# A change to a kernel

A Trainium2 kernel in raw Bass. Each change is traced through the code before it is run; then its result is given, and at the end why.

## The inputs

From the reference program:

~~~python
D_MODEL = 1024
BATCH = 1
SEQ = 256
DEPTH = 1
D_MIX = D_MODEL
HEAD_DIM = 64
D_ATTN = D_MIX // 2
N_Q_HEADS = D_ATTN // HEAD_DIM
N_KV_HEADS = 2
Q_PER_KV = N_Q_HEADS // N_KV_HEADS
WINDOW = 128
BLOCK = WINDOW
D_SSM = D_MIX - D_ATTN
SSM_GROUP = 16
N_SSM_GROUPS = D_SSM // SSM_GROUP
STATE = 64
D_KV = N_KV_HEADS * HEAD_DIM
D_IN = D_ATTN + 2 * D_KV + D_SSM
D_FF = ((8 * D_MODEL // 3 + 127) // 128) * 128
N_MOD = 9
EPS = 1e-6
DEPTH_2 = 2
RMS_EPS = 1e-6
D_FF_2 = 2816
MACARON_WEIGHT = 0.5
N_EVEN = (DEPTH_2 + 1) // 2
N_ODD = DEPTH_2 // 2
POOL_WIDTH = D_MODEL // 2
POOL_GROUPS = 4
POOL_GROUP_DIM = POOL_WIDTH // POOL_GROUPS
POOL_WINDOWS = (2, 4, 8, 16)
HYENA_WIDTH = D_MODEL // 2
HYENA_ORDER = 2
HYENA_SHORT_CONV = 3
HYENA_POS_DIM = 33
HYENA_FILTER_HIDDEN = 64
HYENA_FAST_DECAY_PCT = 0.3
HYENA_SLOW_DECAY_PCT = 1.5
HYENA_DECAY_TARGET = 1e-2
EVEN_IN_WIDTH = POOL_WIDTH + (HYENA_ORDER + 1) * HYENA_WIDTH
EVEN_OUT_WIDTH = POOL_WIDTH + HYENA_WIDTH
def setup_inputs(seed=0):
    out = dict(first_inputs(seed))
    for name, value in second_inputs(seed + 1).items():
        if name != "x":
            out[name + "_2"] = value
    return out
def setup_inputs(seed=0):
    import zlib
    import numpy as np
    out = dict(_drawn_inputs(seed))
    spreads = {}
    factors = {'g_pre_ff1': 3.622,
     'g_post_ff1': 4.798,
     'ssm_a_re': 8.0,
     'ssm_log_step': 2.886,
     'ssm_b_re': 3.159,
     'ssm_b_im': 3.277,
     'ssm_c_re': 3.066,
     'ssm_c_im': 3.217,
     'ssm_b_glu': 8.0,
     'g_attn_out': 2.694,
     'g_ssm_out': 3.086,
     'g_pre_ff2': 3.872,
     'g_post_ff2': 5.959,
     'pool_scale_2': 3.084,
     'mla_q_norm_g_2': 8.0,
     'mla_kv_norm_g_2': 8.0}
    for name, (base, spread) in spreads.items():
        noise = np.random.default_rng([zlib.crc32(name.encode()), seed]).standard_normal(out[name].shape)
        drawn = base * np.exp(spread * noise) if base else spread * noise
        out[name] = __import__('jax').numpy.asarray(drawn.astype(out[name].dtype))
    for name, factor in factors.items():
        out[name] = (out[name] * factor).astype(out[name].dtype)
    return out
~~~

## The kernel

This version passes the check below. Parts that the changes do not touch are left out, as marked.

~~~python
import math
from contextlib import ExitStack
import numpy as np
import concourse.bass as bass
from concourse import mybir
F32 = mybir.dt.float32
F32R = mybir.dt.float32r
I32 = mybir.dt.int32
ALU = mybir.AluOpType
ACT = mybir.ActivationFunctionType
AX = mybir.AxisListType
P = 128
D = 1024
KT = D // P
SEQ = 256
MT = SEQ // P
# ... lines 17 to 20 left out
EPS = 1e-6
HEADS, HD = 8, 64
# ... lines 23 to 29 left out
STAGES = [("ffn", 0), ("mix1", 0), ("ffn", 1), ("ffn", 2), ("mix2", 0), ("ffn", 3),
          ("ffn", 4), ("mix3", 0), ("ffn", 5)]
SIZE = {"ffn": FFN_PANELS, "mix1": MIX1_PANELS, "mix2": MIX2_PANELS, "mix3": MIX3_PANELS}
FIRST = {}
# ... lines 34 to 37 left out
COLS = {}
# ... lines 39 to 53 left out
def build_program(nc, panels, ada, cols, rows, sinks, ssm_mats, tables, pool_mats, rope, near,
                  pool_w, decay, mlp_w, feats, x_in, out, spectrum, last_stage):
    ctx = ExitStack()
    with ctx:
        def sb(name, shape, dt=F32):
            return ctx.enter_context(nc.sbuf_tensor(name, shape, dt))
        def sem(name):
            return ctx.enter_context(nc.semaphore(name))
        X = sb("X", [P, MT, D])
# ... lines 63 to 65 left out
        h_hi = sb("h_hi", [P, KT, SEQ], F32R)
        h_lo = sb("h_lo", [P, KT, SEQ], F32R)
        f_hi = sb("f_hi", [P, 2, SEQ], F32R)
        f_lo = sb("f_lo", [P, 2, SEQ], F32R)
        C = sb("C", [P, N_COLS])
        ident = sb("ident", [P, P])
        ones = sb("ones", [P, P])
        mods = sb("mods", [P, 6, KT])
        pre_scale = sb("pre_scale", [P, 3, KT])
        stat = sb("stat", [P, 64])
        par = sb("par", [P, 20, 16])
        ARENA = 26112
        arena = sb("arena", [P, ARENA])
        def region(at, *shape):
            size = int(np.prod(shape))
            assert at + size <= ARENA, (at, shape)
            v = arena[:, at:at + size]
            if len(shape) == 2:
                return v.rearrange("p (a b) -> p a b", b=shape[1])
# ... lines 85 to 92 stand in the diff
        gate_rows = region(11264, 3, D)
        ssm_raw = region(11264, 4, 256)
        rot_tmp = region(11264, 16, 128)
        b_rows = region(13312, 2, 512)
# ... lines 97 to 99 left out
        ffn_buf = region(25088, 4, SEQ)
        def col(name, i=0, n=1):
            at, _ = COLS[name]
            return C[:, at + i:at + i + n]
        bank = [ctx.enter_context(nc.psum_tensor(f"bank{i}", [P, 512], F32)) for i in range(8)]
# ... lines 105 to 108 left out
        panel_used = sem("panel_used")
        ada_used = sem("ada_used")
        act_order = sem("act_order")
        dve_order = sem("dve_order")
        pool_order = sem("pool_order")
        class Order:
            def __init__(self, eng, s):
                self.eng, self.s, self.n = eng, s, 0
            def __call__(self, ins):
                self.n += 1
                ins.then_inc(self.s, 1)
                self.eng.wait_ge(self.s, self.n)
        def then(eng, ins, s, value):
            ins.then_inc(s, 1)
            eng.wait_ge(s, value)
        def split_hi(act, g0, i=0):
            slot = g0 % RING
            act.wait_ge(raw_loaded[slot], 16 * (g0 // RING + 1) + 16 * i)
            if g0 >= RING:
                act.wait_ge(panel_used, g0 - (RING - 1) + RING * i)
            act.activation(w_hi[:, slot, :], raw[:, slot, :], ACT.Copy).then_inc(hi_ready, 1)
        def split_lo(dve, g0, i=0):
            slot = g0 % RING
            dve.wait_ge(hi_ready, g0 + 1 + RING * i)
            dve.tensor_tensor(w_lo[:, slot, :], raw[:, slot, :], w_hi[:, slot, :].bitcast(F32),
                              ALU.subtract).then_inc(lo_ready, 1)
# ... lines 135 to 139 left out
                split_lo(dve, g)
        def product3(pe, out_ap, wh, wl, xh, xl, start, stop, weights_move=False):
            last = None
            for n, (w, x) in enumerate(((wh, xh), (wh, xl), (wl, xh))):
# ... lines 144 to 155 stand in the diff
                mm.then_inc(panel_used, 1)
            return mm
        def token_product(pe, g0, xh, xl, start, stop, i=0):
            slot = g0 % RING
            pe.wait_ge(lo_ready, g0 + 1 + RING * i)
            mm = None
            for m in range(MT):
                t = slice(m * P, (m + 1) * P)
                for n in range(2):
# ... lines 165 to 246 stand in the diff
        f_lo_done = sem("f_lo_done")
        def ffn_pe(pe, n):
            base, s0 = FIRST[("ffn", n)], FT * n
            def up(f, i=0):
# ... lines 251 to 257 stand in the diff
                g = base + (3 * FT - 1 if stop else 3 * f + 4)
                token_product(pe, g, f_hi[:, f % 2, :], f_lo[:, f % 2, :], start, stop, i)
            def tiles(lo, hi):
                with pe.Fori(lo, hi) as i:
                    up(2, i)
# ... lines 263 to 273 left out
            else:
                tiles(0, FT // 2 - 1)
            down(FT - 1, stop=True)
        def ffn_act(act, n):
            base, s0 = FIRST[("ffn", n)], FT * n
            def hidden(f, i=0):
                act.wait_ge(panel_used, base + (3 * f + 1 if f else 2) + RING * i)
                act.activation(ffn_buf[:, f % 2, :], bank[4 + f % 2][:, 0:SEQ],
                               ACT.Silu).then_inc(silu_done, 1)
                act.wait_ge(hidden_done, s0 + f + 1 + 2 * i)
                act.activation(f_hi[:, f % 2, :], ffn_buf[:, 2 + f % 2, :],
                               ACT.Copy).then_inc(f_hi_done, 1)
            def tiles(lo, hi):
                with act.Fori(lo, hi) as i:
# ... lines 288 to 305 left out
        def ffn_dve(dve, n):
            base, s0 = FIRST[("ffn", n)], FT * n
            def hidden(f, i=0):
                dve.wait_ge(silu_done, s0 + f + 1 + 2 * i)
                if s0 + f >= 2:
                    dve.wait_ge(f_lo_done, s0 + f - 1 + 2 * i)
                dve.tensor_tensor(ffn_buf[:, 2 + f % 2, :], ffn_buf[:, f % 2, :],
                                  bank[4 + f % 2][:, SEQ:2 * SEQ], ALU.mult).then_inc(hidden_done, 1)
                dve.wait_ge(f_hi_done, s0 + f + 1 + 2 * i)
                dve.tensor_tensor(f_lo[:, f % 2, :], ffn_buf[:, 2 + f % 2, :],
                                  f_hi[:, f % 2, :].bitcast(F32), ALU.subtract).then_inc(f_lo_done, 1)
            def tiles(lo, hi, with_ada=False):
                with dve.Fori(lo, hi) as i:
                    for f in (2, 3):
# ... lines 320 to 334 left out
            for f in (FT - 2, FT - 1):
                dve_panels(dve, base + 3 * f + 2, 3)
                hidden(f)
# ... lines 338 to 376 stand in the diff
        const_ready = sem("const_ready")
        column_sums = sem("column_sums")
        mods_done = sem("mods_done")
# ... lines 380 to 382 left out
        c_act = stat[:, 16:16 + KT]
        def ada_add(dve, chunk, k, i=0):
# ... lines 385 to 388 left out
            src = ada_ring[:, slot, :]
# ... lines 390 to 393 left out
            else:
                dve.tensor_scalar(dst, src, c_act[:, 0:1], None, ALU.mult).then_inc(ada_used, 1)
        def sum_columns(pe, part, at):
            mm = None
            for k in range(KT):
                mm = pe.matmul(bank[7][:, at + k:at + k + 1], part[:, k * P:(k + 1) * P],
# ... lines 400 to 721 left out
        NEGMAX, SUMS, SINK, RDEN = range(4)
# ... lines 723 to 757 left out
        root_done = sem("root_done")
        M1 = FIRST[("mix1", 0)]
        def m1_projection_pe(pe):
# ... lines 761 to 767 stand in the diff
            b = bank[4 + head % 2]
            if head >= 2:
                pe.wait_ge(sc_biased, head - 1)
# ... lines 771 to 773 left out
        def attention_values_pe(pe, head):
# ... lines 775 to 778 left out
            for c in range(3):
                tr = pe.transpose(b[:, c * P:(c + 1) * P], scores[:, head, c * P:(c + 1) * P], ident[:, :])
            tr.then_inc(p_in_psum, 1)
# ... lines 782 to 791 left out
        def input_pe(pe, s):
# ... lines 793 to 795 left out
            for part in range(2):
                mm = pe.matmul(bank[2 + s % 2][:, part * SEQ:(part + 1) * SEQ], b_turned[r, part, q, :],
                               u_t[r, q, :], start=True, stop=True)
            mm.then_inc(bu_done, 1)
        def output_pe(pe, s):
# ... lines 801 to 803 left out
            for n, (part, term) in enumerate(((0, 0), (2, 1), (2, 2), (1, 3))):
                mm = pe.matmul(o, c_rows[:, part, s, :], rot_out[:, s % 2, term, :], start=n == 0,
                               stop=n == 3)
            mm.then_inc(y_done, 1)
        def mix1_pe(pe):
            m1_projection_pe(pe)
            pe.wait_ge(m1_evac, 10)
            for m in range(MT):
                tr = pe.transpose(bank[4][:, m * P:(m + 1) * P], v_t[:, m * P:(m + 1) * P], ident[:, :])
            tr.then_inc(v_turned, 1)
# ... lines 814 to 836 left out
            for n in range(4):
                slot_at = M1 + 10 + n // 2
                pe.wait_ge(lo_ready, slot_at + 1)
                mm = channel_product(pe, bank[2 + n // 2][:, (n % 2) * SEQ:(n % 2 + 1) * SEQ], slot_at,
                                     k_tiles=4, at=(n % 2) * 512, k0=4, used=n % 2 == 1)
# ... lines 842 to 845 left out
            for k in range(KT):
                pe.wait_ge(m_lo, k // 2 + 1)
                token_product(pe, M1 + 12 + k, h_hi[:, k, :], h_lo[:, k, :], k == 0, k == KT - 1)
        def turn_attention_pe(pe):
            pe.wait_ge(attn_scaled, 2)
            for k in range(4):
                for m in range(MT):
                    tr = pe.transpose(bank[4 + k // 2][:, (k % 2) * SEQ + m * P:(k % 2) * SEQ + m * P + P],
                                      attn[:, m, k * P:(k + 1) * P], ident[:, :])
                if k % 2:
                    tr.then_inc(attn_turned, 1)
        def mix1_act(act, order):
            for j in range(10):
                split_hi(act, M1 + 3 + j)
                act.wait_ge(panel_used, M1 + j + 1)
                src = bank[4 + j % 2][:, 0:SEQ]
                if j < 4:
                    ins = act.activation(u_t[:, j, :], src, ACT.Copy)
                elif j < 8:
                    ins = act.activation(q_t[:, j - 4, :], src, ACT.Copy, scale=HD ** -0.5)
                else:
                    ins = act.activation(k_t if j == 8 else v_t, src, ACT.Copy)
                ins.then_inc(m1_evac, 1)
            act_panels(act, M1 + 13, 3)
            act.wait_ge(v_turned, 1)
            act.activation(v_tok[:, :, :].rearrange("p m c -> p (m c)"), bank[4][:, 0:SEQ],
                           ACT.Copy).then_inc(v_ready, 1)
            act.wait_ge(sc_max, 3)
            order(act.activation(m1_small[:, SINK, :], m1_small[:, SINK, :], ACT.Exp))
            for head in range(8):
                for b, c in ((0, slice(0, P)), (1, slice(P, 3 * P))):
                    i = 2 * head + b
                    act.activation(scores[:, head, c], scores[:, head, c], ACT.Exp,
                                   bias=m1_small[:, NEGMAX, i:i + 1],
                                   accum_out=m1_small[:, SUMS, i:i + 1]).then_inc(sc_exp, 1)
            for head in range(8):
# ... lines 882 to 884 left out
                act.activation(p_turned[:, head % 2, :], bank[4 + head % 2][:, 0:384],
                               ACT.Copy).then_inc(p_evac, 1)
            for m in range(MT):
                act.wait_ge(attn_done, m + 1)
                act.activation(region(1024 * m, 512), attn[:, m, :], ACT.Square,
                               accum_out=stat[:, 32 + m:33 + m]).then_inc(attn_squares, 1)
            for k in range(4):
                act.wait_ge(attn_turned, k // 2 + 1)
                act.activation(h32[:, k, :], bank[4 + k // 2][:, (k % 2) * SEQ:(k % 2 + 1) * SEQ],
                               ACT.Copy, scale=col("g_attn", k)).then_inc(m_evac, 1)
            for b in range(2):
                act.wait_ge(m_evac, 2 * b + 2)
                act.activation(h_hi[:, 2 * b:2 * b + 2, :], h32[:, 2 * b:2 * b + 2, :],
                               ACT.Copy).then_inc(m_hi, 1)
            for b in range(2):
# ... lines 900 to 902 left out
                act.activation(h_hi[:, 4 + 2 * b:6 + 2 * b, :], y32[:, r, :], ACT.Copy).then_inc(y_hi, 1)
            for n in range(4):
                act.wait_ge(panel_used, M1 + 11 + n // 2)
                act.activation(gate_in[:, n, :], bank[2 + n // 2][:, (n % 2) * SEQ:(n % 2 + 1) * SEQ],
                               ACT.Sigmoid, bias=col("b_glu", n)).then_inc(sig_done, 1)
            act_panels(act, M1 + 16, 2)
            for n in range(4):
# ... lines 910 to 912 left out
                act.activation(y_squares[:, n % 2, :], gate_in[:, n, :], ACT.Square).then_inc(gsq_done, 1)
            act.wait_ge(gsum_done, 4)
            order(act.activation(rms_row, bank[4][:, 0:SEQ], ACT.Copy, scale=1.0 / 512, bias=EPS))
            act.activation(rms_row, rms_row, ACT.Sqrt).then_inc(root_done, 1)
            for b in range(2, 4):
                act.wait_ge(m_evac, 2 * b + 2)
                act.activation(h_hi[:, 2 * b:2 * b + 2, :], h32[:, 2 * b:2 * b + 2, :],
                               ACT.Copy).then_inc(m_hi, 1)
            act_panels(act, M1 + 18, 5)
# ... lines 922 to 928 stand in the diff
                if s >= 2:
                    pool.wait_ge(y_done, s - 1)
                z = rot_in[:, 1, :, :]
# ... lines 932 to 935 left out
                if s == 13:
                    for m in range(MT):
                        pool.wait_ge(attn_squares, m + 1)
                        ss = stat[:, 32 + m:33 + m]
                        order(pool.tensor_scalar(ss, ss, 1.0 / 512, EPS, ALU.mult, ALU.add))
                        pool.tensor_tensor(ss, ss, stat[:, MINUS_HALF:MINUS_HALF + 1],
                                           ALU.pow).then_inc(attn_rstd, 1)
# ... lines 943 to 960 left out
        def mix1_dve(dve, order):
# ... lines 962 to 964 left out
            def bias(head):
# ... lines 966 to 973 left out
            def maxima():
# ... lines 975 to 979 left out
                for b in range(2):
                    dve.tensor_tensor(sx[:, :, b], sink_row, mx[:, :, b], ALU.subtract).then_inc(sc_max, 1)
# ... lines 982 to 1078 left out
        def mix2_loads(pool):
            pool.wait_ge(x_done, 12)
# ... lines 1081 to 1087 left out
        def forward_pe(pe, first_bank, o):
            pe.wait_ge(z_evac, MT * (o + 1))
            for f in range(2):
                for s in range(2):
                    for m in range(MT):
                        mm = pe.matmul(bank[first_bank + 2 * f + s][:, :],
                                       forward[:, s, m, f * P:(f + 1) * P], z_tok[:, m, :],
                                       start=m == 0, stop=m == MT - 1)
                    mm.then_inc(z_spectrum, 1)
        def inverse_pe(pe, o):
            pe.wait_ge(spectra_product, 4 * o + 4)
            for c in range(4):
                for f in range(2):
                    for s in range(2):
                        mm = pe.matmul(bank[6 + c // 2][:, (c % 2) * SEQ:(c % 2 + 1) * SEQ],
                                       product[:, 2 * f + s, c * P:(c + 1) * P], inverse[:, s, f, :],
                                       start=f + s == 0, stop=f + s == 2)
                mm.then_inc(z_back, 1)
        def turn_z_pe(pe, first_bank):
            for m in range(MT):
                for c in range(4):
                    tr = pe.transpose(bank[first_bank + m][:, c * P:(c + 1) * P],
                                      conv[:, c, m * P:(m + 1) * P], ident[:, :])
                tr.then_inc(z_turned, 1)
        def mix2_pe(pe):
            for j in range(4):
                g = M2 + j
# ... lines 1115 to 1120 stand in the diff
                                      h_hi[:, k, t], h_lo[:, k, t], k == 0, k == KT - 1,
                                      weights_move=True)
                mm.then_inc(panel_used, 1)
            def parts(lo, hi):
                for j in range(lo, hi):
                    if j >= 2:
                        pe.wait_ge(conv_done, j - 1)
                    channel_product(pe, bank[4 + j % 2][:, 0:SEQ], M2 + 4 + j)
# ... lines 1129 to 1131 left out
            for g in range(4):
                for m in range(MT):
                    mm = pe.matmul(bank[6 + g // 2][:, (g % 2) * SEQ:(g % 2 + 1) * SEQ],
                                   a_tok[:, m, g * P:(g + 1) * P], averages[:, MT * g + m, :],
                                   start=m == 0, stop=m == MT - 1)
                if g % 2:
                    mm.then_inc(averages_done, 1)
# ... lines 1139 to 1141 left out
            for g in range(4):
                if g % 2 == 0:
                    pe.wait_ge(averages_evac, g // 2 + 1)
                mm = pe.matmul(bank[6 + g // 2][:, (g % 2) * SEQ:(g % 2 + 1) * SEQ], pool_ws[:, g, :],
                               averaged[:, g, :], start=True, stop=True)
                if g % 2:
                    mm.then_inc(grouped_done, 1)
# ... lines 1149 to 1161 left out
        def mix2_act(act, order):
            def centre(j):
                act.wait_ge(panel_used, M2 + 5 + j)
                tile = (j + 8) % 12
                act.activation(conv[:, j, :], bank[4 + j % 2][:, 0:SEQ], ACT.Identity,
                               scale=col("conv_w", 12 + tile),
                               bias=col("conv_b", tile)).then_inc(conv_centre, 1)
            def evac_z(first_bank, n):
                for m in range(MT):
                    act.wait_ge(z_turned, n + m + 1)
                    act.activation(z_tok[:, m, :], bank[first_bank + m][:, :], ACT.Copy).then_inc(z_evac, 1)
            def high(b):
                r = slice(2 * b, 2 * b + 2)
                act.activation(h_hi[:, r, :], h32[:, r, :], ACT.Copy).then_inc(m2_hi, 1)
# ... lines 1176 to 1300 left out
        M3 = FIRST[("mix3", 0)]
        def mix3_loads(pool):
            pool.wait_ge(x_done, 20)
# ... lines 1304 to 1310 stand in the diff
                               latent_sq[:, n, :], start=n != 1, stop=n != 0)
            mm.then_inc(latent_sums, 1)
            pe.wait_ge(latent_lo, 1)
            for n in range(8):
                channel_product(pe, bank[4 + n // 2][:, SEQ * (n % 2):SEQ * (n % 2) + SEQ],
                                M3 + 4 + n // 4, k_tiles=2, at=256 * (n % 4), used=n % 4 == 3)
            pe.wait_ge(k_rope_done, 1)
            for n in range(8):
                channel_product(pe, bank[n // 2][:, SEQ * (n % 2):SEQ * (n % 2) + SEQ],
                                M3 + 6 + n // 4, k_tiles=2, at=256 * (n % 4), used=n % 4 == 3)
            for n in range(8):
                if n % 2 == 0:
                    pe.wait_ge(q_evac, n // 2 + 1)
                channel_product(pe, bank[4 + n // 2][:, SEQ * (n % 2):SEQ * (n % 2) + SEQ],
                                M3 + 8, k_tiles=1, at=P * n, k0=2, used=n == 7)
            pe.wait_ge(q_rope_read, 1)
            token_product(pe, M3 + 9, h_hi[:, 2, :], h_lo[:, 2, :], True, True)
            def score(h):
                if h >= 2:
                    pe.wait_ge(soft_exp, 2 * h - 2)
                for m in range(MT):
                    mm = pe.matmul(bank[4 + h % 2][:, SEQ * m:SEQ * m + SEQ],
                                   q_rows[0:QK, h, P * m:P * m + P], k_rows[0:QK, h, :],
                                   start=True, stop=True)
                mm.then_inc(scored, 1)
            def turn(h):
# ... lines 1337 to 1339 left out
                for m in range(MT):
                    for c in range(MT):
                        tr = pe.transpose(bank[6 + h % 2][:, SEQ * c + P * m:SEQ * c + P * m + P],
                                          probs[:, h % 2, SEQ * m + P * c:SEQ * m + P * c + P], ident[:, :])
                tr.then_inc(probs_turned, 1)
            def weigh(h):
                pe.wait_ge(probs_evac, h + 1)
                for m in range(MT):
                    for c in range(MT):
                        mm = pe.matmul(bank[2 * m + h // 8][:, 64 * (h % 8):64 * (h % 8) + 64],
                                       probs_by_key[:, h % 2, SEQ * c + P * m:SEQ * c + P * m + P],
                                       values[:, c, 64 * h:64 * h + 64], start=c == 0, stop=c == 1)
                mm.then_inc(head_done, 1)
# ... lines 1353 to 1364 left out
            for b in range(4):
                pe.wait_ge(divided, 2 + b // 2 * 2)
                for j in range(2):
                    for m in range(MT):
                        tr = pe.transpose(bank[4 + b][:, j * SEQ + m * P:j * SEQ + (m + 1) * P],
                                          attended[:, m, (2 * b + j) * P:(2 * b + j + 1) * P], ident[:, :])
                tr.then_inc(attended_turned, 1)
# ... lines 1372 to 1379 left out
        def mix3_act(act, order):
            act_panels(act, M3 + 3, 3)
            act.wait_ge(panel_used, M3 + 2)
            act.activation(latent_sq[:, 0:2, :].rearrange("p t q -> p (t q)"), bank[0][:, :],
                           ACT.Square).then_inc(latent_squares, 1)
            act.wait_ge(panel_used, M3 + 3)
# ... lines 1386 to 1427 left out
        def mix3_dve(dve, order):
# ... lines 1429 to 1462 left out
            dve.wait_ge(panel_used, M3 + 9)
            for b in range(2, 4):
                for odd in range(2):
                    ins = dve.tensor_copy(by_head(k_rows, b, odd), of_bank(b, odd))
                    if odd:
                        ins.then_inc(kv_dve, 1)
                    else:
                        order(ins)
            dve.wait_ge(panel_used, M3 + 10)
# ... lines 1472 to 1502 left out
            for b in range(4):
                dve.wait_ge(m3_hi, b + 1)
                r = slice(2 * b, 2 * b + 2)
                dve.tensor_tensor(h_lo[:, r, :].rearrange("p k t -> p (k t)"), bank[4 + b][:, :],
                                  h_hi[:, r, :].bitcast(F32).rearrange("p k t -> p (k t)"),
                                  ALU.subtract).then_inc(m3_lo, 1)
            dve_panels(dve, M3 + 16, 5)
# ... lines 1510 to 1517 stand in the diff
                slot = g0 % RING
                if g0 >= RING:
                    sp.wait_ge(lo_ready, g0 - (RING - 1) + RING * i)
                sp.dma_start(raw[:, slot, :], panels[g0 + RING * i]).then_inc(raw_loaded[slot], 16)
# ... lines 1522 to 1527 left out
            sp.dma_start(X[:, :, :], x_in.rearrange("(m p) d -> p m d", p=P)).then_inc(x_loaded, 16)
# ... lines 1529 to 1547 left out
        def _(pool):
            order = Order(pool, pool_order)
            pool.memset(ones[:, :], 1.0).then_inc(const_ready, 1)
            pool.memset(stat[:, MINUS_HALF - 1:MINUS_HALF + 1], -0.5).then_inc(const_ready, 1)
# ... lines 1552 to 1556 left out
            for at, (kind, n) in enumerate(stages):
                if kind == "mix1":
                    mix1_pool(pool, order)
                if at < 3:
                    add_pool(pool, at, order)
                norm_pool(pool, at + 1, order)
                if at == 2:
                    mix2_loads(pool)
                if at == 4:
                    mix3_loads(pool)
# ... lines 1567 to 1574 stand in the diff
            order = Order(act, act_order)
            act.dma_start(ident[:, :], tables[0]).then_inc(small_loaded, 16)
            act.dma_start(feat_t, feats).then_inc(spec_loaded, 16)
# ... lines 1578 to 1604 left out
        def _(dve):
            order = Order(dve, dve_order)
            ada_next = iter(range(16))
            def spare():
                a = next(ada_next, None)
                if a is not None:
# ... lines 1611 to 1615 left out
                spare()
            spectrum_dve(dve, order, spare)
            for _ in range(16):
# ... lines 1619 to 1625 stand in the diff
                    if n == 0:
                        ada_rest_dve(dve, order)
                elif kind == "mix1":
                    mix1_dve(dve, order)
                elif kind == "mix2":
# ... lines 1631 to 1646 stand in the diff
            pe.wait_ge(small_loaded, 32)
            spectrum_pe(pe)
            ada_first_pe(pe)
            norm_pe(pe, 0)
            for at, (kind, n) in enumerate(stages):
                if kind == "ffn":
                    ffn_pe(pe, n)
                elif kind == "mix1":
                    mix1_pe(pe)
                elif kind == "mix2":
# ... lines 1657 to 1661 left out
def stream_of_panels(a):
# ... lines 1663 to 1667 left out
    def ffn(gate, up, down):
        g, u, d = columns(gate), columns(up), down.reshape(FT, P, D)
        order = [g[0], u[0]]
# ... lines 1671 to 1699 left out
    for kind, n in STAGES:
# ... lines 1701 to 1733 left out
        hi = np.clip(t - w // 2 + w, 0, SEQ)
# ... lines 1735 to 1785 left out
    result = run_bass_kernel_spmd(nc, [arrays], core_ids=[0])
    return result.results[0]["out"].reshape(1, SEQ, D)
~~~

## The check

Each version is built for the chip and then run in the instruction-level simulator with its race detector on. The run must end, and the outputs must be finite and agree with the reference within bounds. A version can fail by a data race, a semaphore race, a deadlock, NaN or inf, wrong values, a read of memory that it has not written, or a refusal by the build. The simulator fills memory that was never written with NaN and refuses most reads of bytes that still belong to an earlier tile. The race detector takes semaphore waits and drains, with what follows from them, as order. Queue order serves between TensorE's matmuls and transposes, except in the row-tile case below; on another engine it does not order a compute instruction's write after an earlier compute instruction's read, whatever the distance. It also counts as data races, when nothing orders them, two engines on one PSUM bank and 32-partition quadrant, reads included; two matmuls from different row tiles of one tiling mode into one bank and quadrant; and two Pool instructions in which different Q7 cores both read or both write the same 16 partitions, the cores being counted from each operand's start partition. A wait on an engine's compute instruction covers its earlier compute instructions. Most reads of SBUF or PSUM bytes last written under another tensor's name are refused, padding included.

## Change 1, to the kernel above

~~~diff
--- before.py
+++ after.py
@@ -85,8 +85,9 @@
             if len(shape) == 3:
                 return v.rearrange("p (a b c) -> p a b c", b=shape[1], c=shape[2])
             return v
-        xhat = region(0, MT, D)
+        gated_sum = region(0, MT, D)
         h32 = region(2048, KT, SEQ)
+        squares = region(2048, 4, 512)
         acc = region(0, 7, D)
         acc0 = region(4096, 2, D)
         ada_ring = region(7168, ADA_RING, D)
@@ -144,12 +145,14 @@
                 a, b = (x, w) if weights_move else (w, x)
                 last = pe.matmul(out_ap, a, b, start=start and n == 0, stop=stop and n == 2)
             return last
-        def channel_product(pe, out_ap, g0, i=0, k_tiles=KT, at=0, k0=0, used=True):
+        def channel_product(pe, out_ap, g0, i=0, k_tiles=KT, at=0, k0=0, used=True, norm=None):
             slot = g0 % RING
             pe.wait_ge(lo_ready, g0 + 1 + RING * i)
             mm = None
             for k in range(k_tiles):
                 w = slice(at + k * P, at + (k + 1) * P)
+                if norm is not None:
+                    pe.wait_ge(h_lo_done, KT * norm + k + 1)
                 mm = product3(pe, out_ap, w_hi[:, slot, w], w_lo[:, slot, w], h_hi[:, k0 + k, :],
                               h_lo[:, k0 + k, :], k == 0, k == k_tiles - 1)
             if used:
@@ -165,82 +168,82 @@
                     w = slice(n * 512, (n + 1) * 512)
                     mm = product3(pe, bank[2 * m + n][:, :], w_hi[:, slot, w], w_lo[:, slot, w],
                                   xh[:, t], xl[:, t], start, stop, weights_move=True)
+                    if stop and 2 * m + n < 3:
+                        mm.then_inc(result_ready, 1)
             mm.then_inc(panel_used, 1)
+        result_ready = sem("result_ready")
         square_done = sem("square_done")
         rstd_done = sem("rstd_done")
-        xhat_done = sem("xhat_done")
+        diag_done = sem("diag_done")
         turned = sem("turned")
-        evac_act = sem("evac_act")
-        evac_dve = sem("evac_dve")
         h_hi_done = sem("h_hi_done")
         h_lo_done = sem("h_lo_done")
         x_done = sem("x_done")
-        SS, RS = 0, 2
+        SS, RS, RSS, RRS = 0, 4, 6, 10
         MINUS_HALF = 63
+        diag = sb("diag", [P, MT, P])
         def norm_scalars(n):
             if n in (0, 1, 2):
                 return pre_scale[:, n, :], mods[:, 2 * n, :]
             at, _ = COLS["norm_g"]
             return C[:, at + (n - 3) * KT:at + (n - 2) * KT], None
+        def mean_square(act, q, source, at):
+            return act.activation(squares[:, q, :], source, ACT.Square, scale=D ** -0.5,
+                                  accum_out=stat[:, at + q:at + q + 1])
+        def quarter(q):
+            return slice((q % 2) * 512, (q % 2) * 512 + 512)
         def norm_act_squares(act, n):
-            act.wait_ge(x_done, 4 * n) if n else act.wait_ge(x_loaded, 16)
-            for m in range(MT):
-                act.activation(xhat[:, m, :], X[:, m, :], ACT.Square,
-                               accum_out=stat[:, SS + m:SS + m + 1]).then_inc(square_done, 1)
+            if n == 0:
+                act.wait_ge(x_loaded, 16)
+            for q in range(4):
+                if n:
+                    act.wait_ge(x_done, 4 * (n - 1) + q + 1)
+                mean_square(act, q, X[:, q // 2, quarter(q)], SS).then_inc(square_done, 1)
         def norm_act_rest(act, n):
             sc, sh = norm_scalars(n)
-            for b in (0, 2):
-                act.wait_ge(turned, 4 * n + b + 1)
-                for j in range(2):
-                    k = 2 * b + j
-                    ps = bank[4 + b][:, j * SEQ:(j + 1) * SEQ]
-                    act.activation(h32[:, k, :], ps, ACT.Identity, scale=sc[:, k:k + 1],
-                                   bias=0.0 if sh is None else sh[:, k:k + 1]).then_inc(evac_act, 1)
-            for b in range(4):
-                act.wait_ge(*((evac_act, 4 * n + b + 2) if b % 2 == 0 else (evac_dve, 4 * n + b + 1)))
-                act.activation(h_hi[:, 2 * b:2 * b + 2, :], h32[:, 2 * b:2 * b + 2, :],
-                               ACT.Copy).then_inc(h_hi_done, 1)
+            for k in range(KT):
+                if k % 2 == 0:
+                    act.wait_ge(turned, 4 * n + k // 2 + 1)
+                ps = bank[4 + k // 2][:, (k % 2) * SEQ:(k % 2 + 1) * SEQ]
+                act.activation(h_hi[:, k, :], ps, ACT.Identity, scale=sc[:, k:k + 1],
+                               bias=0.0 if sh is None else sh[:, k:k + 1]).then_inc(h_hi_done, 1)
+        def rstd_pool(pool, order, squares_at, rstd_at, m):
+            two = stat[:, squares_at + 2 * m:squares_at + 2 * m + 2]
+            rs = stat[:, rstd_at + m:rstd_at + m + 1]
+            order(pool.tensor_scalar(rs, two[:, 0:1], two[:, 1:2], EPS, ALU.add, ALU.add))
+            return pool.tensor_tensor(rs, rs, stat[:, MINUS_HALF:MINUS_HALF + 1], ALU.pow)
         def norm_pool(pool, n, order):
             for m in range(MT):
-                pool.wait_ge(square_done, 2 * n + m + 1)
-                ss = stat[:, SS + m:SS + m + 1]
-                rs = stat[:, RS + m:RS + m + 1]
-                order(pool.tensor_scalar(rs, ss, 1.0 / D, EPS, ALU.mult, ALU.add))
-                pool.tensor_tensor(rs, rs, stat[:, MINUS_HALF:MINUS_HALF + 1],
-                                   ALU.pow).then_inc(rstd_done, 1)
-        def norm_dve(dve, n):
+                pool.wait_ge(square_done, 4 * n + 2 * m + 2)
+                rstd_pool(pool, order, SS, RS, m).then_inc(rstd_done, 1)
+        def norm_dve(dve, n, order):
             for m in range(MT):
                 dve.wait_ge(rstd_done, 2 * n + m + 1)
-                dve.tensor_scalar(xhat[:, m, :], X[:, m, :], stat[:, RS + m:RS + m + 1], None,
-                                  ALU.mult).then_inc(xhat_done, 1)
+                dve.tensor_scalar(diag[:, m, :], ident[:, :], stat[:, RS + m:RS + m + 1], None,
+                                  ALU.mult).then_inc(diag_done, 1)
             sc, sh = norm_scalars(n)
-            for b in (1, 3):
-                dve.wait_ge(turned, 4 * n + b + 1)
-                for j in range(2):
-                    k = 2 * b + j
-                    ps = bank[4 + b][:, j * SEQ:(j + 1) * SEQ]
+            for b in range(4):
+                dve.wait_ge(h_hi_done, KT * n + 2 * b + 2)
+                for k in (2 * b, 2 * b + 1):
+                    ps = bank[4 + b][:, (k % 2) * SEQ:(k % 2 + 1) * SEQ]
+                    hi = h_hi[:, k, :].bitcast(F32)
                     if sh is None:
-                        ins = dve.tensor_scalar(h32[:, k, :], ps, sc[:, k:k + 1], None, ALU.mult)
+                        ins = dve.scalar_tensor_tensor(out=h_lo[:, k, :], in0=ps, scalar=sc[:, k:k + 1],
+                                                       in1=hi, op0=ALU.mult, op1=ALU.subtract)
                     else:
-                        ins = dve.tensor_scalar(h32[:, k, :], ps, sc[:, k:k + 1], sh[:, k:k + 1],
-                                                ALU.mult, ALU.add)
-                    ins.then_inc(evac_dve, 1)
-            for b in range(4):
-                dve.wait_ge(h_hi_done, 4 * n + b + 1)
-                r = slice(2 * b, 2 * b + 2)
-                dve.tensor_tensor(h_lo[:, r, :], h32[:, r, :], h_hi[:, r, :].bitcast(F32),
-                                  ALU.subtract).then_inc(h_lo_done, 1)
+                        order(dve.tensor_scalar(h32[:, k, :], ps, sc[:, k:k + 1], sh[:, k:k + 1],
+                                                ALU.mult, ALU.add))
+                        ins = dve.tensor_tensor(h_lo[:, k, :], h32[:, k, :], hi, ALU.subtract)
+                    ins.then_inc(h_lo_done, 1)
         def norm_pe(pe, n):
             for m in range(MT):
-                pe.wait_ge(xhat_done, 2 * n + m + 1)
-                for b in range(4):
-                    for j in range(2):
-                        k = 2 * b + j
-                        tr = pe.transpose(bank[4 + b][:, j * SEQ + m * P:j * SEQ + (m + 1) * P],
-                                          xhat[:, m, k * P:(k + 1) * P], ident[:, :])
-                    if m == MT - 1:
-                        tr.then_inc(turned, 1)
-            pe.wait_ge(h_lo_done, 4 * n + 4)
+                pe.wait_ge(diag_done, 2 * n + m + 1)
+                for k in range(KT):
+                    at = (k % 2) * SEQ + m * P
+                    mm = pe.matmul(bank[4 + k // 2][:, at:at + P], X[:, m, k * P:(k + 1) * P],
+                                   diag[:, m, :], start=True, stop=True)
+                    if m == MT - 1 and k % 2:
+                        mm.then_inc(turned, 1)
         silu_done = sem("silu_done")
         hidden_done = sem("hidden_done")
         f_hi_done = sem("f_hi_done")
@@ -251,7 +254,8 @@
                 g = base + max(3 * f - 1, 0)
                 if s0 + f >= 2:
                     pe.wait_ge(hidden_done, s0 + f - 1 + 2 * i)
-                channel_product(pe, bank[4 + f % 2][:, 0:SEQ], g, i)
+                channel_product(pe, bank[4 + f % 2][:, 0:SEQ], g, i,
+                                norm=STAGES.index(("ffn", n)) if f == 0 else None)
                 channel_product(pe, bank[4 + f % 2][:, SEQ:2 * SEQ], g + 1, i)
             def down(f, i=0, start=False, stop=False):
                 pe.wait_ge(f_lo_done, s0 + f + 1 + 2 * i)
@@ -338,39 +342,43 @@
             dve_panels(dve, base + 3 * FT + 2, 1)
         result_squares = sem("result_squares")
         result_rstd = sem("result_rstd")
-        RSS, RRS = 4, 8
+        times_gate = sem("times_gate")
         def last_panel(kind, n):
             return FIRST[(kind, n)] + SIZE[kind]
-        def add_act(act, kind, n, r):
-            act.wait_ge(panel_used, last_panel(kind, n))
+        def wait_result(eng, at, kind, n, q):
+            if q < 3:
+                eng.wait_ge(result_ready, 3 * at + q + 1)
+            else:
+                eng.wait_ge(panel_used, last_panel(kind, n))
+        def add_act(act, kind, n, at):
             for q in range(4):
-                act.activation(xhat[:, q // 2, (q % 2) * 512:(q % 2) * 512 + 512], bank[q][:, :],
-                               ACT.Square,
-                               accum_out=stat[:, RSS + q:RSS + q + 1]).then_inc(result_squares, 1)
-        def add_pool(pool, r, order):
-            pool.wait_ge(result_squares, 4 * r + 4)
-            order(pool.tensor_tensor(stat[:, RRS:RRS + 2], stat[:, RSS:RSS + 4:2],
-                                     stat[:, RSS + 1:RSS + 4:2], ALU.add))
-            order(pool.tensor_scalar(stat[:, RRS:RRS + 2], stat[:, RRS:RRS + 2], 1.0 / D, EPS,
-                                     ALU.mult, ALU.add))
-            pool.tensor_tensor(stat[:, RRS:RRS + 2], stat[:, RRS:RRS + 2],
-                               stat[:, MINUS_HALF - 1:MINUS_HALF + 1], ALU.pow).then_inc(result_rstd, 1)
-        def add_dve(dve, kind, n, r, order):
-            if r is not None:
-                dve.wait_ge(result_rstd, r + 1)
-            else:
-                dve.wait_ge(panel_used, last_panel(kind, n))
+                wait_result(act, at, kind, n, q)
+                mean_square(act, q, bank[q][:, :], RSS).then_inc(result_squares, 1)
+        def add_pool(pool, at, order):
+            for m in range(MT):
+                pool.wait_ge(result_squares, 4 * at + 2 * m + 2)
+                rstd_pool(pool, order, RSS, RRS, m).then_inc(result_rstd, 1)
+        def add_dve(dve, kind, n, at):
+            if at >= 3:
+                for q in range(4):
+                    wait_result(dve, at, kind, n, q)
+                    x = X[:, q // 2, quarter(q)]
+                    dve.scalar_tensor_tensor(out=x, in0=bank[q][:, :],
+                                             scalar=0.5 if kind == "ffn" else 1.0, in1=x,
+                                             op0=ALU.mult, op1=ALU.add).then_inc(x_done, 1)
+                return
             for q in range(4):
-                m, c = q // 2, slice((q % 2) * 512, (q % 2) * 512 + 512)
-                if r is None:
-                    dve.scalar_tensor_tensor(out=X[:, m, c], in0=bank[q][:, :],
-                                             scalar=0.5 if kind == "ffn" else 1.0, in1=X[:, m, c],
-                                             op0=ALU.mult, op1=ALU.add).then_inc(x_done, 1)
-                    continue
-                order(dve.scalar_tensor_tensor(out=xhat[:, m, c], in0=bank[q][:, :],
-                                               scalar=stat[:, RRS + m:RRS + m + 1],
-                                               in1=gate_rows[:, r, c], op0=ALU.mult, op1=ALU.mult))
-                dve.tensor_tensor(X[:, m, c], X[:, m, c], xhat[:, m, c], ALU.add).then_inc(x_done, 1)
+                dve.wait_ge(result_squares, 4 * at + q + 1)
+                dve.tensor_tensor(gated_sum[:, q // 2, quarter(q)], bank[q][:, :],
+                                  gate_rows[:, at, quarter(q)], ALU.mult).then_inc(times_gate, 1)
+            dve.wait_ge(times_gate, 4 * at + 4)
+            for q in range(4):
+                m = q // 2
+                dve.wait_ge(result_rstd, 2 * at + m + 1)
+                x = X[:, m, quarter(q)]
+                dve.scalar_tensor_tensor(out=x, in0=gated_sum[:, m, quarter(q)],
+                                         scalar=stat[:, RRS + m:RRS + m + 1], in1=x,
+                                         op0=ALU.mult, op1=ALU.add).then_inc(x_done, 1)
         c_ready = sem("c_ready")
         x_loaded = sem("x_loaded")
         small_loaded = sem("small_loaded")
@@ -761,7 +769,7 @@
             for j in range(10):
                 if j >= 2:
                     pe.wait_ge(m1_evac, j - 1)
-                channel_product(pe, bank[4 + j % 2][:, 0:SEQ], M1 + j)
+                channel_product(pe, bank[4 + j % 2][:, 0:SEQ], M1 + j, norm=1 if j == 0 else None)
         def attention_pe(pe, head):
             kv, j = head // 4, head % 4
             r = slice(64 * kv, 64 * kv + 64)
@@ -922,7 +930,7 @@
         def mix1_pool(pool, order):
             pool.wait_ge(x_done, 4)
             pool.dma_start(sink_row, sinks.partition_broadcast(P)).then_inc(near_loaded, 16)
-            pool.wait_ge(h_lo_done, 4 * 1 + 4)
+            pool.wait_ge(h_lo_done, 2 * KT)
             pool.dma_start(near_sb, near).then_inc(near_loaded, 16)
             for s in range(STATE_TILES):
                 pool.wait_ge(states_done, 2 * s + 2)
@@ -1115,6 +1123,7 @@
                 pe.wait_ge(lo_ready, g + 1)
                 for half in range(2):
                     k, w = 2 * j + half, slice(512 * half, 512 * half + 512)
+                    pe.wait_ge(h_lo_done, KT * 4 + k + 1)
                     for m in range(MT):
                         t = slice(m * P, (m + 1) * P)
                         mm = product3(pe, bank[m][:, :], w_hi[:, g % RING, w], w_lo[:, g % RING, w],
@@ -1304,7 +1313,8 @@
             pool.dma_start(rope_t, rope).then_inc(rope_loaded, 16)
         def mix3_pe(pe):
             for j in range(4):
-                channel_product(pe, bank[(0, 0, 1, 2)[j]][:, SEQ * (j == 1):SEQ * (j == 1) + SEQ], M3 + j)
+                channel_product(pe, bank[(0, 0, 1, 2)[j]][:, SEQ * (j == 1):SEQ * (j == 1) + SEQ],
+                                M3 + j, norm=7 if j == 0 else None)
             for n in range(3):
                 pe.wait_ge(latent_squares, 1 + n // 2)
                 mm = pe.matmul(bank[3][:, SEQ * (n // 2):SEQ * (n // 2) + SEQ], ones[:, :],
@@ -1510,8 +1520,10 @@
         stages = STAGES[:last_stage]
         block = ctx.enter_context(nc.Block())
         out_stored = sem("out_stored")
+        final_done = sem("final_done")
         final_loaded = sem("final_loaded")
-        final_row = region(2048, D)
+        final_row = region(4096, D)
+        final = region(5120, MT, D)
         @block.sync
         def _(sp):
             def load_panel(g0, i=0):
@@ -1567,8 +1579,8 @@
                 if at + 1 == len(stages):
                     pool.dma_start(final_row[:, :], rows[6:7, :].partition_broadcast(P)).then_inc(final_loaded, 16)
             for m in range(MT):
-                pool.wait_ge(xhat_done, 2 * len(stages) + m + 1)
-                pool.dma_start(out[m * P:(m + 1) * P, :], xhat[:, m, :]).then_inc(out_stored, 16)
+                pool.wait_ge(final_done, m + 1)
+                pool.dma_start(out[m * P:(m + 1) * P, :], final[:, m, :]).then_inc(out_stored, 16)
             pool.wait_ge(out_stored, 32)
         @block.scalar
         def _(act):
@@ -1619,7 +1631,7 @@
                 spare()
             ada_first_dve(dve, order)
             dve_panels(dve, 0, 3)
-            norm_dve(dve, 0)
+            norm_dve(dve, 0, order)
             for at, (kind, n) in enumerate(stages):
                 if kind == "ffn":
                     ffn_dve(dve, n)
@@ -1631,16 +1643,16 @@
                     mix2_dve(dve, order)
                 else:
                     mix3_dve(dve, order)
-                add_dve(dve, kind, n, at if at < 3 else None, order)
+                add_dve(dve, kind, n, at)
                 if at + 1 < len(stages):
-                    norm_dve(dve, at + 1)
+                    norm_dve(dve, at + 1, order)
             dve.wait_ge(final_loaded, 16)
             last = len(stages)
             for m in range(MT):
                 dve.wait_ge(rstd_done, 2 * last + m + 1)
-                dve.scalar_tensor_tensor(out=xhat[:, m, :], in0=X[:, m, :],
+                dve.scalar_tensor_tensor(out=final[:, m, :], in0=X[:, m, :],
                                          scalar=stat[:, RS + m:RS + m + 1], in1=final_row[:, :],
-                                         op0=ALU.mult, op1=ALU.mult).then_inc(xhat_done, 1)
+                                         op0=ALU.mult, op1=ALU.mult).then_inc(final_done, 1)
         @block.tensor
         def _(pe):
             pe.wait_ge(const_ready, 2)
~~~

### Trace

1. Hunks in order.
- `xhat` becomes `gated_sum` (arena 0..2047); `squares` takes 2048..4095, the floats of `h32`.
- `channel_product` gains `norm`, a wait on `h_lo_done` per k tile.
- `token_product` increments `result_ready` on the first three output blocks when `stop` is set.
- The norm is rewritten: `diag`, `diag_done`, squares by quarter, `stat` columns SS 0-3, RS 4-5, RSS 6-9, RRS 10-11, banks 4-7, `h_hi_done` and `h_lo_done` now 8 per norm.
- `up` passes `norm` for f == 0. `add_act`, `add_pool` and `add_dve` move to `wait_result`, `times_gate` and two `result_rstd` per stage.
- mix1, mix2 and mix3 take `h_lo_done` waits at norms 1, 4 and 7.
- `final` and `final_row` move to 5120 and 4096, with `final_done`.

2. Is the new norm matmul the right arithmetic? `pe.matmul(bank[4 + k // 2][:, at:at + P], X[:, m, k * P:(k + 1) * P], diag[:, m, :], start=True, stop=True)` gives X_chunk.T @ diag(rstd): feature rows, token columns, each token scaled by its rstd. For k=0, m=0 it fills bank 4 columns 0-127; k=1, m=1 fills 384-511. Each group is one matmul. The Trainium skill's PSUM page says `first_mm` clears bits and not data, so the four blocks of a bank survive one another. Operands are fp32 in SBUF and the output is PSUM, which is legal.

3. Could norm_pe write banks 4-7 over earlier readers? It waits on `diag_done` (DVE), which follows `rstd_done` (Pool), which follows `square_done` (ACT). From norm 1 on, earlier DVE and ACT reads are therefore covered.

4. Readers inside the norm. PE's `turned` reaches 4n+1 on k=1, m=1, then PE goes on to bank 5. ACT reads bank 4 for k=0 and 1, giving `h_hi_done` 8n+2. DVE waits for exactly that (`KT * n + 2 * b + 2`, b=0), so ACT and DVE never share bank 4. For b=3 the value is 8n+8, the norm's last. These pairings hold.

5. What replaces the removed `pe.wait_ge(h_lo_done, 4 * n + 4)`? That line held PE until DVE had finished the norm. Now only `pe.wait_ge(h_lo_done, KT * norm + k + 1)` remains, inside the k loop. Question: when PE passes k=0, does DVE still read the bank PE writes?
- Norm 1, into mix1: `channel_product(pe, bank[4 + j % 2][:, 0:SEQ], M1 + j, norm=1 if j == 0 else None)`, j=0, so bank 4 columns 0-255. At k=0 PE waits for `h_lo_done` >= 9.
- DVE at b=0 runs `for k in (2 * b, 2 * b + 1)`. k=0 reads bank 4 columns 0-255 and its `h_lo` write makes the count 9. Then k=1 reads `ps = bank[4 + 0][:, 256:512]`, the same bank on all four quadrants, and brings the count to 10.
- PE at 9 issues three matmuls into bank 4 for k=0; it waits for 10 only before k=1. DVE's k=1 read of bank 4 comes after the increment that released PE. It signals nothing that PE has waited for.

6. Can another wait close this pair? The only other wait before that matmul is `pe.wait_ge(lo_ready, g0 + 1 + RING * i)`. `ffn_dve` ends with `dve_panels(dve, base + 3 * FT + 2, 1)`, three panels into the next stage, so panel M1 was split before norm 1 began. `if j >= 2` does not apply at j=0. The `m1_projection_pe` body is fully printed. Nothing orders the two.

7. Does it occur earlier? In ffn 0, `up(0)` writes `bank[4 + f % 2][:, 0:SEQ]`, bank 4, with `norm=STAGES.index(("ffn", 0))` = 0. PE goes at `h_lo_done` 1, and `dve_panels(dve, 0, 3)` had already run. DVE's second `dve.tensor_scalar(h32[:, 1, :], ps, ...)` still has bank 4 to read. The call of `up(0)` is left out, but the body and the norm before it are printed. The columns differ, so the values would be right, but the PSUM page states that a TensorE write beside a VectorE read on one bank and quadrant collides even at disjoint columns. This pair is unordered at the first norm.

8. mix2 and mix3 write banks 0-1 first, while the norm reads 4-7. For k=2j+half, mix2 waits for 8*4+k+1, with no shared bank there.

9. `result_ready` count. Each stage is assumed to add 3, with waits at 3*at+q+1. But mix3 also calls `token_product(pe, M3 + 9, h_hi[:, 2, :], h_lo[:, 2, :], True, True)` midway, with stop set, adding 3 more. For `at`=7 the values 22-24 are met by that call if the earlier stages added 3 each (mix2's output lines are left out). At `at`=8 the values 25-27 are then met by mix3's output projection, before ffn 5 finishes `down(FT - 1, stop=True)`. The final stage's DVE reads of banks 0-2 lose their order against PE unless a trailing panel split supplies it; that depends on RING and `dve_panels`, which are left out. This would be a second race, much later.

10. Other places. `gated_sum` is written by DVE and read by DVE after `times_gate` 4*at+4, so the read-after-write has its wait. `squares` shares floats with `h32`, but in the norm ACT writes it before `turned`, and DVE writes `h32` after `h_hi_done`. The overlap with `acc` (0..7167) hangs on the left-out ada lines. `final` is written by DVE, and the Pool store waits on `final_done`. `stat` columns stop at 11, below `c_act` at 16. `scalar_tensor_tensor` has one PSUM input (`in0`) and SBUF for the others, which is legal.

11. Ranking. The bank 4 overlap between PE's k=0 matmuls and DVE's k=1 read is met first, at norm 0, and repeats at mix1 where every relevant line is printed. It does not depend on timing, since no semaphore joins the two. The stray `result_ready` increments come later. The forecast is a data race by PSUM bank conflict; the building lines show no refusal and no cycle of waits.

Verdict before the run: it fails with a data race (chance of passing: 4 in 100).

### Result

The version failed with a data race.

~~~text
PsumBankConflict: PSUM bank conflict (core 0): PE WRITE(bank4) and the earlier DVE READ(bank4) both use PSUM bank 4, partitions 0-31, and nothing orders them: the earlier instruction is DVE instruction #117 and engine PE is only synchronized with DVE instructions through #116.
Prior Instruction I-2465 : DVE TensorScalarPtr out=[dt.float32@arena_set+2304:[[26112, 128], [1, 256]]] in=[dt.float32@bank4_set+256:[[512, 128], [1, 256]], dt.float32@pre_scale_set+1:[[24, 128], [1, 1]], dt.float32@mods_set+1:[[48, 128], [1, 1]]] op0=AluOpType.mult reverse0=False op1=AluOpType.add reverse1=False apply_transpose=False is_tensor_scalar_addr=False is_scalar_tensor_tensor=False is_tensor_tensor_scan=False negate_second_output=False  update:S[dve_order]++1
Current Instruction I-4359 :  PE Matmult wait:S[h_lo_done]>=1 out=[dt.float32@bank4_set:[[512, 128], [1, 256]]] in=[dt.float32r@h_hi_set:[[2048, 128], [1, 256]], dt.float32r@w_hi_set:[[6144, 128], [1, 128]]] start_tensor_calc=True stop_tensor_calc=False tile_size=(128, 128) tile_position=(0, 0) 
~~~

## Trying a fix

Step 7 found it: `h_lo_done` >= 1 frees PE's bank 4 write; DVE #117, the k=1 read at column 256, follows #116. The first matmul needs count 2, at ffn 0 and mix1 alike. Step 9's stray `result_ready` increments in mix3 are mended too.

~~~diff
--- before.py
+++ after.py
@@ -153,5 +153,5 @@
                 w = slice(at + k * P, at + (k + 1) * P)
                 if norm is not None:
-                    pe.wait_ge(h_lo_done, KT * norm + k + 1)
+                    pe.wait_ge(h_lo_done, KT * norm + max(k, 1) + 1)
                 mm = product3(pe, out_ap, w_hi[:, slot, w], w_lo[:, slot, w], h_hi[:, k0 + k, :],
                               h_lo[:, k0 + k, :], k == 0, k == k_tiles - 1)
@@ -159,5 +159,5 @@
                 mm.then_inc(panel_used, 1)
             return mm
-        def token_product(pe, g0, xh, xl, start, stop, i=0):
+        def token_product(pe, g0, xh, xl, start, stop, i=0, result=True):
             slot = g0 % RING
             pe.wait_ge(lo_ready, g0 + 1 + RING * i)
@@ -169,5 +169,5 @@
                     mm = product3(pe, bank[2 * m + n][:, :], w_hi[:, slot, w], w_lo[:, slot, w],
                                   xh[:, t], xl[:, t], start, stop, weights_move=True)
-                    if stop and 2 * m + n < 3:
+                    if result and stop and 2 * m + n < 3:
                         mm.then_inc(result_ready, 1)
             mm.then_inc(panel_used, 1)
@@ -1335,5 +1335,5 @@
                                 M3 + 8, k_tiles=1, at=P * n, k0=2, used=n == 7)
             pe.wait_ge(q_rope_read, 1)
-            token_product(pe, M3 + 9, h_hi[:, 2, :], h_lo[:, 2, :], True, True)
+            token_product(pe, M3 + 9, h_hi[:, 2, :], h_lo[:, 2, :], True, True, result=False)
             def score(h):
                 if h >= 2:
~~~

Count 8n+2 follows both DVE reads of bank 4, and DVE had waited for ACT's reads there; banks 5-7 are reached only after count 8n+8. With `result=False` each stage should add three to `result_ready`, provided the left-out output lines of mix2 and mix3 call `token_product` once with `stop`; otherwise a deadlock follows. The main remaining risk is `squares` over `acc` near the left-out ada lines. Chance of passing: 73 in 100.

The patched version passed the check.

The run passed, so the reported pair is closed, though the patched version was not run on a chip. The patch cures it, giving up only one count of early start at k = 0; mix3 also pays it, though its first product goes to bank 0. "The first matmul needs count 2, at ffn 0 and mix1 alike" holds for ffn 0; mix1 needs 10. The `result=False` hunk was not run alone; its count rests on a guess at left-out output lines. The try's "otherwise a deadlock follows" holds only for too few such calls; too many would release the readers early instead.

## Why change 1 failed

The rule that decides the case is the PSUM page's: a TensorE write and a VectorE read of one bank and quadrant collide even at disjoint columns. Before the change DVE read only banks 5 and 7 in the norm, and `pe.wait_ge(h_lo_done, 4 * n + 4)` held PE until DVE had finished the norm. The change lets DVE read bank 4 as well and frees PE after DVE's first `h_lo` tile. That page reports error 1004 and mostly wrong data in colliding reads, so on a chip the pair can do harm wherever the two accesses overlap in time.

The trace in hindsight. The forecast of a data race was right. Steps 5 and 7 decided it; step 7 named the reported pair.

Step 7 is false in "The columns differ, so the values would be right": the PSUM page says colliding reads mostly get wrong data, disjoint columns included.

Step 6 rests on the left-out body of `dve_panels`, so step 11's "every relevant line is printed" is too strong for mix1; step 7 rests on the left-out call of `up(0)`, and step 10 leaves the overlap with `acc` to left-out lines.

Step 9's count holds if each stage's output adds three: mix3's mid call supplies 22-24, and its output then supplies 25-27. The failing run stopped at the first fault and did not test this, so a race there is only likely. The patched version takes the stray increments away through `if result and stop` and `result=False`.

To carry over. When one wait for a whole stage is split into waits per tile, check for each early release which PSUM bank and 32-partition quadrants the freed instruction uses, and whether another engine still has a read or a write there that no wait covers, at other columns included.
